# A change to a kernel

A Trainium2 kernel in raw Bass. Each change is traced through the code before it is run; then its result is given, and at the end why.

## The inputs

From the reference program:

~~~python
D_MODEL = 1024
BATCH = 1
SEQ = 256
DEPTH = 2
N_MIXERS = 2
ROPE_THETA = 500000.0
ROT_DIM = 16
Q_BLOCK = 128
NORM_EPS = 1e-6
NEG_INF = -1e30
DA_HEAD_DIM = 64
DA_V_DIM = 2 * DA_HEAD_DIM
DA_HEADS = D_MODEL // DA_V_DIM
NSA_HEAD_DIM = 64
NSA_HEADS = D_MODEL // NSA_HEAD_DIM
NSA_KV_GROUPS = 2
NSA_HEADS_PER_GROUP = NSA_HEADS // NSA_KV_GROUPS
NSA_CMP_BLOCK = 32
NSA_CMP_STRIDE = 16
NSA_CMP_HIDDEN = 4 * NSA_HEAD_DIM
NSA_SEL_BLOCK = 64
NSA_TOP_N = 16
NSA_WINDOW = 512
NSA_FORCE = 1e4
NSA_IN_DIM = NSA_HEADS * NSA_HEAD_DIM + 6 * NSA_KV_GROUPS * NSA_HEAD_DIM + 3 * NSA_HEADS
MOE_GROUPS = 4
MOE_EXPERTS_PER_GROUP = 8
MOE_EXPERTS = MOE_GROUPS * MOE_EXPERTS_PER_GROUP
MOE_TOP_K = 2
MOE_HIDDEN = D_MODEL // 4
GRID_W = 64
ROPE_THETA_2 = 10000.0
EPS = 1e-6
PLE_DIM = 256
MLA_HEADS = 8
MLA_Q_LORA = 256
MLA_KV_LORA = 128
MLA_NOPE = 64
MLA_ROPE = 32
MLA_V = 64
GLA_HEADS = 4
GLA_DK = 64
GLA_DV = 128
GLA_GATE_RANK = 16
GLA_GATE_NORM = 16.0
GLA_CHUNK = 64
def setup_inputs(seed=0):
    out = dict(first_inputs(seed))
    for name, value in second_inputs(seed + 1).items():
        if name != "x":
            out[name + "_2"] = value
    return out
def setup_inputs(seed=0):
    import zlib
    import numpy as np
    out = dict(_drawn_inputs(seed))
    spreads = {}
    factors = {'diff_lambda': 6.576,
     'diff_subln_g': 3.99,
     'nsa_cmp_pos': 8.0,
     'nsa_cmp_b1': 8.0,
     'moe_b_group': 8.0,
     'moe_b_expert': 6.658,
     'mla_q_norm_2': 8.0,
     'mla_kv_norm_2': 8.0,
     'gla_gate_w_fwd_2': 4.258,
     'gla_gate_b_fwd_2': 8.0,
     'gla_gate_w_bwd_2': 4.289,
     'gla_gate_b_bwd_2': 8.0,
     'gla_norm_2': 8.0,
     'gqa_q_norm_2': 8.0,
     'gqa_k_norm_2': 8.0,
     'ple_gate_b_2': 8.0}
    for name, (base, spread) in spreads.items():
        noise = np.random.default_rng([zlib.crc32(name.encode()), seed]).standard_normal(out[name].shape)
        drawn = base * np.exp(spread * noise) if base else spread * noise
        out[name] = __import__('jax').numpy.asarray(drawn.astype(out[name].dtype))
    for name, factor in factors.items():
        out[name] = (out[name] * factor).astype(out[name].dtype)
    return out
~~~

## The kernel

This version passes the check below. Parts that the changes do not touch are left out, as marked.

~~~python
import itertools
import math
from contextlib import ExitStack
import numpy as np
import concourse.bass as bass
from concourse import mybir
F32 = mybir.dt.float32
BF16 = mybir.dt.bfloat16
I32 = mybir.dt.int32
U32 = mybir.dt.uint32
ALU = mybir.AluOpType
ACT = mybir.ActivationFunctionType
AX = mybir.AxisListType.X
P = 128
T = 256
# ... lines 16 to 27 left out
NCMP = T // 16 - 1
# ... lines 29 to 40 left out
def _layout():
    at = 0
    for name, n in (("ident", P), ("ones", P), ("mean", P), ("before", P), ("inv_freq", 1),
# ... lines 44 to 46 left out
                    ("fold", 2 * NCMP), ("cmp_ok", TT * NCMP), ("cmp_bd", 2),
# ... lines 48 to 58 left out
ADA_STEP = {"diff": (0, 1, 2, 3, 7), "nsa": (1, 5, 9)}
ADA_X = {"diff": 0, "nsa": 6}
ADA_ROUTER = {0: 5, 1: 9}
def shape_constants():
# ... lines 63 to 89 left out
    own = np.array([E1_FIXED.index(e) if e in E1_FIXED else -1 for e in range(E1)])
# ... lines 91 to 114 left out
    put("fold", (i[:, None] % 32 == np.arange(2 * NCMP)[None, :]).astype(np.float32))
    end = np.arange(NCMP) * 16 + 31
    put("cmp_ok", np.concatenate([(end[None, :] <= (i + P * tt)[:, None]) for tt in range(TT)], 1).astype(np.float32))
    put("cmp_bd", ((i[:, None] % 32 // 16 == np.arange(2)[None, :]) & (i[:, None] % 16 < NCMP)).astype(np.float32))
# ... lines 119 to 122 left out
def program(nc, A, out):
    ctx = ExitStack()
    with ctx:
# ... lines 126 to 132 left out
        ps = ctx.enter_context(nc.psum_tensor("ps", [P, 8, 512], F32))
# ... lines 134 to 173 left out
        misc = sb("misc", [P, 64])
# ... lines 175 to 178 left out
        eps_col = misc[:, 63:64]
# ... lines 180 to 219 left out
        rstd, away = misc[:, 50:52], misc[:, 52:54]
# ... lines 221 to 304 left out
        ph["nsa"] = len(jobs)
# ... lines 306 to 334 left out
        sc_rows = sqb[:, 0:512].rearrange("p (g t) -> p g t", g=2)
# ... lines 336 to 347 left out
        job(A["nsa_cmp_w2"][0, 0], 2, 64, f,
            copy_to((lambda b: ps[0:64, b, 0:2 * NCMP].rearrange("p (g n) -> p g n", g=2), kcmp[0:64, :, 0, 0:NCMP]),
                    (lambda b: ps[64:P, b, 0:2 * NCMP].rearrange("p (g n) -> p g n", g=2), kcmp[64:P, :, 1, 0:NCMP])),
# ... lines 351 to 359 left out
        for _ in ADA_STEP["nsa"]:
# ... lines 361 to 409 left out
        for tt in range(TT):
# ... lines 411 to 467 left out
        phases = ["diff", "diff_out", "nsa", "nsa_out", "even", "even_out", "gate0", "value0", "odd", "odd_out",
# ... lines 469 to 520 left out
        for s in range(4):
            ropes.append((pair_dst(qT, s), 2, 0, P, SWAP_16, cd, sd, ("job", span["nsa"][s])))
# ... lines 523 to 535 left out
        r_end = len(ropes)
# ... lines 537 to 578 left out
        def step(kind, pairs, rows, first=True, last=True, out=None, scale=64 ** -0.5, coef=None, cmp=None):
            steps.append(dict(kind=kind, pairs=pairs, rows=rows, first=first, last=last, out=out, scale=scale,
                              coef=coef, cmp=cmp, causal=kind in ("diff", "nsa"), n=len(steps)))
# ... lines 582 to 584 left out
        for c in range(C):
            g = c // 4
            for i, w in enumerate("sw"):
                step("nsa", [(qT[r, c, :], kdup[w][r, g, :], [vsw[w][:, tt, 64 * g:64 * g + 64] for tt in range(TT)])
# ... lines 589 to 593 left out
        for c in range(C):
            kv = c // 2
            step("gqa", [(qT[r, c, :], kT[r, kv, :], [vo[:, tt, 64 * kv:64 * kv + 64] for tt in range(TT)])
                         for r in half_rows], half_rows, out=oT[:, c, :])
        st_span = {k: [x for x in steps if x["kind"] == k] for k in ("diff", "nsa", "mla", "gqa")}
        o_after, outs = {}, 0
        for k, xs in st_span.items():
            for x in xs:
# ... lines 602 to 604 left out
        o_user, users = {}, []
        for k, xs in st_span.items():
            for i, x in enumerate(xs):
                if k == "nsa" and i == 0:
                    o_user["pc"] = len(users)
# ... lines 610 to 612 left out
                o_user[x["n"]] = len(users) - 1
                if x["last"] and (at := i) in ADA_STEP.get(k, ()):
                    a = ADA_X[k] + ADA_STEP[k].index(at)
                    o_user["ada", a] = len(users)
                    users.append(("ada_evac", 1 + a + 1))
        first_step = {k: xs[0]["n"] for k, xs in st_span.items()}
        def ropes_needed(x):
            c = x["n"] - first_step[x["kind"]]
            return {"diff": 5 + c // 2, "nsa": r_even, "mla": r_even + 2 + c, "gqa": r_odd + max(4, 3 + c // 2)}[x["kind"]]
        def rope_bank(i):
            if i < r_end - 2:
                return 2 + i % 2
            return 6 if i == r_end - 2 else o_user[st_span["gqa"][1]["n"]] % 2
        soft = {k: [flat(hT)[:, 1024 * x:1024 * x + 1024] for x in range(2)] for k in ("diff", "nsa", "gqa")}
# ... lines 627 to 633 left out
        def stat(x, what):
            a = ("max", "bias", "sum", "coef").index(what)
# ... lines 636 to 647 left out
        gdec = [misc[:, 16 + 16 * d:32 + 16 * d].rearrange("p (a n) -> p a n", a=2) for d in range(2)]
# ... lines 649 to 675 left out
        def _(sp):
# ... lines 677 to 743 left out
            def load_experts2(l):
# ... lines 745 to 767 left out
                sp.wait_ge(S("v_done"), st_span[("mla", "gqa")[l]][-1]["n"] + 1)
# ... lines 769 to 800 left out
            load_jobs("nsa")
# ... lines 802 to 817 left out
        def _(pe):
# ... lines 819 to 821 left out
            def tr(dst, src, k=P):
                return nc.tensor.transpose(dst, src, ident[0:k, 0:k])
# ... lines 824 to 848 left out
            def rope(i):
                buf, n, r0, rows, rot, _, _, need = ropes[i]
                await_need(pe, need)
                if i >= r_odd + 2:
                    pe.wait_ge(S("rope_done"), i - 1)
                if i == r_end - 1:
                    await_need(pe, ("job", ph["odd_out"] - 1))
                rr = slice(r0, r0 + rows)
                mmul(ps[rr, rope_bank(i), 0:n * T], rot[rr, rr], buf[rr, :], start=True, stop=True)\
                    .then_inc(S("rope_mm"), 1)
# ... lines 859 to 870 left out
            def pn_spread(i):
                n, w = pns[i][0][0].shape[-1], pns[i][1].shape[-1]
                pe.wait_ge(S("pn_inv"), [i in b for b in pn_batch].index(True) + 1)
# ... lines 874 to 917 left out
            def turn_pair(n, a):
                pe.wait_ge(S(x_pair(n, a)[0]), x_pair(n, a)[1])
                for tt in range(TT):
                    for c in (2 * a, 2 * a + 1):
                        last = tr(ps[:, tok_bank(tt) + c // 4, P * (c % 4):P * (c % 4) + P], xT[:, c, P * tt:P * tt + P])
# ... lines 923 to 976 left out
            def ada_other(x):
                ada_part(ADA_FIRST + x, ps[:, o_bank(o_user["ada", x]), 0:T])
            def ada_columns(xs, banks):
                pe.wait_ge(S("ada_evac"), 1 + xs[-1] + 1)
                for i, x in enumerate(xs):
                    for h in range(2):
                        last = tr(ps[:, banks[i // 2], T * (i % 2) + P * h:T * (i % 2) + P * h + P],
                                  ada_rows[x][:, P * h:P * h + P])
                last.then_inc(S("modT_mm"), 1)
            def scores(x):
                n, b = x["n"], 2 + 2 * (x["n"] % 2)
                pe.wait_ge(S("rope_done"), ropes_needed(x))
                if x["kind"] == "mla":
                    pe.wait_ge(S("att_go"), 2)
                    await_need(pe, ("job", ev_kv + n - first_step["mla"]))
                if n >= 2:
                    pe.wait_ge(S("exp_done"), n - 1)
                if x["causal"]:
                    for u, (q, k, _) in enumerate(x["pairs"]):
                        mmul(ps[:, b + u, 0:P], q[:, 0:P], k[:, 0:P], start=True, stop=False, skip_group_check=True)
                    for u, (q, k, _) in enumerate(x["pairs"]):
                        mmul(ps[:, b + u, P:P + T], q[:, P:T], k, start=False, stop=False, skip_group_check=True)
                    for u in range(2):
                        for o0 in (0, T):
                            last = mmul(ps[:, b + u, o0:o0 + P], identb[:, :], trib[:, :], start=False,
                                        stop=o0 == T, skip_group_check=True)
                else:
                    for tt in range(TT):
                        for u, (q, k, _) in enumerate(x["pairs"]):
                            last = mmul(ps[:, b + u, T * tt:T * tt + T], q[:, P * tt:P * tt + P], k,
                                        start=True, stop=True, skip_group_check=True)
                last.then_inc(S("s_done"), 1)
            def attention(name):
                xs = st_span[name]
                ada = ADA_STEP.get(name, ())
                def transposes(x):
                    n, p = x["n"], p_of(x)
                    pe.wait_ge(S("p_ready"), n + 1)
                    if n == first_step["gqa"]:
                        pe.wait_ge(S("rope_done"), r_end - 1)
                        pe.wait_ge(S("pn_done"), 14)
                    if x["kind"] == "diff":
                        if n >= 2:
                            pe.wait_ge(S("pt_ready"), n - 1)
                        for i in range(3):
                            last = tr(ps[:, 6 + n % 2, P * i:P * i + P], p[:, 1, P * i:P * i + P])
                    else:
                        if n >= 1:
                            pe.wait_ge(S("pt_ready"), n)
                        for u in range(2):
                            for i, blk_ in enumerate([0, 1, 2] if x["causal"] else [0, 2, 1, 3]):
                                last = tr(ps[:, 6 + u, P * i:P * i + P], p[:, u, P * blk_:P * blk_ + P])
                    last.then_inc(S("t_done"), 1)
                def values(x):
                    n, pt = x["n"], pt_of(x)
                    user = o_user[n]
                    pe.wait_ge(S("pt_ready"), n + 1)
                    if n == first_step["gqa"] + 1:
                        pe.wait_ge(S("rope_done"), r_end)
                    b = o_bank(user) if x["first"] else user % 2
                    done = x["last"] and x["cmp"] is None
                    if x["kind"] == "diff":
                        v = x["pairs"][0][2]
                        for i, (tt, on) in enumerate(((0, 0), (1, 0), (1, 1))):
                            last = mmul(ps[:, b, P * tt:P * tt + P], pt[:, 0, P * i:P * i + P], v[on],
                                        start=on == 0, stop=on == tt, skip_group_check=True)
                    elif x["causal"]:
                        for u, r in enumerate(x["rows"]):
                            mmul(ps[r, b, 0:T], x["pairs"][u][2][0], pt[:, u, 0:T], start=x["first"], stop=False,
                                 skip_group_check=True)
                        for u, r in enumerate(x["rows"]):
                            last = mmul(ps[r, b, P:T], x["pairs"][u][2][1], pt[:, u, T:T + P], start=False, stop=done,
                                        skip_group_check=True)
                        if x["cmp"] is not None:
                            j, g = x["cmp"] % 4, x["cmp"] // 4
                            rr = slice(32 * j, 32 * j + 32)
                            if x["cmp"] == 0:
                                pe.wait_ge(S("pct_ready"), 1)
                                pe.wait_ge(S("vbd_ready"), 1)
                            last = mmul(ps[:, b, 0:T], vbd[rr, g, :, :].rearrange("p e d -> p (e d)"), PcT[rr, g, :],
                                        start=False, stop=True, skip_group_check=True)
                    else:
                        for i in range(2):
                            for u, r in enumerate(x["rows"]):
                                last = mmul(ps[r, b, 0:T], x["pairs"][u][2][i], pt[:, u, T * i:T * i + T],
                                            start=i == 0, stop=i == 1, skip_group_check=True)
# ... lines 1063 to 1081 stand in the diff
                        for g in range(2):
                            for tt in range(TT):
# ... lines 1084 to 1095 stand in the diff
            def turn_heads(s):
                pe.wait_ge(S("pn_done"), s + 1)
                if s >= 2:
                    pe.wait_ge(S("pn_sq"), s - 1)
                for h, tt in itertools.product(range(2), range(TT)):
                    at = P * (2 * s + h)
                    last = tr(ps[:, 6 + s % 2, T * h + P * tt:T * h + P * tt + P], h_tok[:, tt, at:at + P])
                last.then_inc(S("pn_mm"), 1)
            def rank_of(sel, n, m):
                pe.wait_ge(S("sel_ready"), m + 1)
                mmul(ps[:, 5, 0:n], K("before"), sel[:, 0, :], start=True, stop=True)
                mmul(ps[:, 5, 64:64 + n], K("ones"), sel[:, 0, :], start=True, stop=False)
                return mmul(ps[:, 5, 64:64 + n], K("before"), sel[:, 1, :], start=False, stop=True)
            def route1(m):
                ada_part(ADA_FIRST + ADA_ROUTER[m], ps[:, 0, 0:T])
                idle_products(1, 4)
                sel = rt_sel(E1)
                pe.wait_ge(S("sel_ready"), m + 1)
                mmul(ps[0:32, 4, 320:321], sel[:, 0, :], K("ones")[:, 0:1], start=True, stop=False)
                mmul(ps[0:32, 4, 320:321], sel[:, 1, :], K("ones")[:, 0:1], start=False, stop=True)\
                    .then_inc(S("blocks_mm"), 1)
                rank_of(sel, E1, m).then_inc(S("rank_mm"), 1)
                pe.wait_ge(S("blocks_ready"), 2 * m + 1)
                mmul(ps[:, 4, 64:96], rt_nblkB, K("before")[0:32, 0:32], start=True, stop=True)
# ... lines 1120 to 1128 left out
            def route2(m):
                pe.wait_ge(S("aff_ready"), m - 1)
                for tt in range(TT):
                    last = tr(ps[0:E2, 5, 256 + P * tt:256 + P * tt + P], affL[:, 0, tt, 0:E2])
# ... lines 1133 to 1135 left out
                for tt in range(TT):
                    last = tr(ps[:, 5, 128 + 16 * tt:144 + 16 * tt], rt_selT[:, P * tt:P * tt + P], k=E2)
# ... lines 1138 to 1147 left out
            def experts1(m):
# ... lines 1149 to 1167 left out
                def gate_up(g):
                    xs = xpair[(g - 1) // 2 % 2 if g else 1]
                    s0 = P * ((g - 1) % 2) if g else 0
                    pe.wait_ge(S("e1_xg_ready"), x0 + (min(g + 3, E1_HALVES) if g else 1))
                    for a in range(2):
# ... lines 1173 to 1175 left out
                        for k in range(C):
                            if g == 0 and a == 0 and k == 4:
                                pe.wait_ge(S("e1_xg_ready"), x0 + 2)
                            for j in range(4):
                                last = mmul(ps[32 * j:32 * j + 32, a, 0:ff], xs[:, k, s0 + 32 * j:s0 + 32 * j + 32],
# ... lines 1181 to 1193 left out
                def hidden_T(g):
                    pe.wait_ge(S("e1_hid"), g0 + g + 1)
                    for c in range(2):
                        last = tr(ps[:, 6, P * c:P * c + P], hid[:, c:ff:2])
# ... lines 1198 to 1231 left out
            def experts2(m):
                l = m - 2
                def slot_of(i, s):
                    if i == 0 and s in GUESTS:
                        g = GUESTS.index(s)
# ... lines 1237 to 1241 left out
                def turn_weights(i):
                    pe.wait_ge(S("DA_ready"), E2_GROUPS * l + i + 1)
                    for tt in range(TT):
                        last = tr(ps[:, 6, P * tt:P * tt + P], DAg[:, tt, :])
# ... lines 1246 to 1305 left out
                for i in range(E2_GROUPS):
                    n = E2_GROUPS * l + i + 1
                    if i:
                        turn_weights(i)
                        if i == 1:
                            pe.wait_ge(S("p_in"), 16 * (l + 1))
                            for k in range(2):
                                for tt in range(TT):
                                    last = tr(ps[:, 7, T * k + P * tt:T * k + P * tt + P], hT[:, tt, P * k:P * k + P])
# ... lines 1315 to 1318 left out
                    for c in range(C):
                        last = tr(ps[:, 4 + c // 4, P * (c % 4):P * (c % 4) + P], hid2[:, c:E2_FF:C])
# ... lines 1321 to 1367 left out
            def gla_scores():
                for d in range(2):
# ... lines 1370 to 1376 left out
                    for c in range(2):
                        for tt in range(TT):
                            last = tr(ps[:, 2 + d, T * tt + P * c:T * tt + P * c + P], kd[d][:, c, P * tt:P * tt + P])
# ... lines 1380 to 1413 left out
            for c in range(C):
                for tt in range(TT):
                    last = tr(ps[:, c // 2, T * (c % 2) + P * tt:T * (c % 2) + P * tt + P],
# ... lines 1417 to 1420 left out
            for a in range(3):
                last = tr(ps[:, 4, P * a:P * a + P], rowsA[:, a, :])
# ... lines 1423 to 1428 left out
            for b in range(2 * ADA_FIRST):
                last = tr(ps[:, 3, P * b:P * b + P], ada_rows01[:, P * b:P * b + P])
            last.then_inc(S("modT_mm"), 1)
            pe.wait_ge(S("spread_in"), 1)
            mmul(ps[:, 7, 0:1], K("ones", 1), misc[0:1, 8:9], start=True, stop=True).then_inc(S("spread_mm"), 1)
            project(span["diff"][:4])
            pe.wait_ge(S("consts_rest"), 16)
            project(span["diff"][4:10])
            for x in st_span["diff"][:2]:
                scores(x)
            project(span["diff"][10:])
            attention("diff")
            for s in range(4):
                turn_heads(s)
            ada_columns(range(0, 5), (2, 3, 4))
            pe.wait_ge(S("pn_sq"), 4)
            norm_router(1, "diff_out")
            route1(0)
            experts1(0)
            norm(2)
            project(range(ph["nsa"], nsa_w2))
            pe.wait_ge(S("proj_evac"), acts_before[nsa_w2])
            for t in range(2):
                for m in range(2):
                    for half in range(2):
# ... lines 1454 to 1459 stand in the diff
                for tt in range(TT):
                    last = tr(ps[:, 7, 256 * i + P * tt:256 * i + P * tt + P], kT[:, 4 + i, P * tt:P * tt + P])
            last.then_inc(S("vt_mm"), 1)
            pe.wait_ge(S("proj_evac"), acts_before[nsa_src["cmp"]] + 1)
            for c in range(C):
                r = 32 * (c % 4)
                last = mmul(ps[r:r + 32, 6, T * (c // 4):T * (c // 4) + T],
                            kcmp[:, c // 4, :, :].rearrange("p e n -> p (e n)"), qT[:, c, :], start=True, stop=True)
            last.then_inc(S("vt_mm"), 1)
            attention("nsa")
            pe.wait_ge(S("o_evac"), o_after["nsa"])
            ada_columns(range(6, 9), (2, 3))
            norm_router(3, "nsa_out")
            route1(1)
            experts1(1)
            norm(4)
            pe.wait_ge(S("kpe_in"), 16)
            project([ev_lr, ev_gq])
            gla_gates()
            project([ev_gk, ev_gv[0]])
            gla_sums()
            project([ev_gv[1]])
            gla_scores()
# ... lines 1483 to 1493 left out
            for x in st_span["mla"][:2]:
                scores(x)
# ... lines 1496 to 1505 left out
            def inside(s):
# ... lines 1507 to 1509 left out
                if s:
                    rope(r_odd + s)
            for s in range(4):
                project(span["odd"][2 + s:3 + s], lambda s=s: inside(s))
                pn_spread(9 + s)
                if s == 0:
                    rope(r_odd)
            for x in st_span["gqa"][:2]:
                scores(x)
            project(span["odd"][6:7])
            pn_sums(7)
            rope(r_odd + 4)
            project(span["odd"][7:8])
            pn_spread(13)
            attention("gqa")
            pe.wait_ge(S("o_evac"), o_after["gqa"])
# ... lines 1526 to 1529 left out
        def _(act):
# ... lines 1531 to 1549 left out
            def std(n):
                act.wait_ge(S("sq_mm"), plain(n) + 1)
                w = 64 if n else T
                func(st[:, 0:w], ps[:, 2, 0:w], ACT.Sqrt, bias=eps_col, scale=1.0 / D).then_inc(S("std_ready"), 1)
# ... lines 1554 to 1579 left out
            def pn_roots(b):
                act.wait_ge(S("pn_mm"), pn_batch[b][-1] + 1)
                for size in sorted({pns[i][2] for i in pn_batch[b]}):
# ... lines 1583 to 1585 left out
                    last = func(pn[:, cols], ps[:, 7, cols], ACT.Sqrt, bias=eps_col, scale=1.0 / size)
# ... lines 1587 to 1594 left out
            def exps(x):
                n, p, b = x["n"], p_of(x), 2 + 2 * (x["n"] % 2)
                act.wait_ge(S("nm_ready"), n + 1)
                if n >= 2:
                    act.wait_ge(S("t_done"), n - 1)
                for tt, cols in enumerate([slice(0, P), slice(P, P + T)] if x["causal"] else
                                          [slice(0, T), slice(T, 2 * T)]):
                    for u in range(2):
                        a = 2 * tt + u
                        last = func(p[:, u, cols], ps[:, b + u, cols], ACT.Exp, bias=stat(x, "bias")[:, a:a + 1],
                                    scale=x["scale"], accum_out=stat(x, "sum")[:, a:a + 1])
                last.then_inc(S("exp_done"), 1)
            def attention(name):
                xs = st_span[name]
                ada = ADA_STEP.get(name, ())
                def move(x):
                    n, pt = x["n"], pt_of(x)
                    act.wait_ge(S("t_done"), n + 1)
                    if n >= 2:
                        act.wait_ge(S("v_done"), n - 1)
                    if x["kind"] == "diff":
                        last = func(pt[:, 0, 0:384], ps[:, 6 + n % 2, 0:384], ACT.Copy)
                    elif x["causal"]:
                        last = func(pt[:, :, 0:384], ps[:, 6:8, 0:384], ACT.Copy)
                    else:
                        last = func(pt, ps[:, 6:8, :], ACT.Copy)
                    last.then_inc(S("pt_ready"), 1)
                def after(i):
                    if i in ada:
# ... lines 1624 to 1638 stand in the diff
                            .then_inc(S("pct_ready"), 1)
                    if i >= 3:
                        after(i - 3)
                    if name == "diff" and i >= 3:
                        head_squares(i - 3)
                if name == "diff":
                    func(misc[:, 54:55], eps_col, ACT.Sqrt)
                move(xs[-1])
                if name == "diff":
                    for h in range(5, 8):
                        last = head_squares(h)
                    link(last)
                    func(pn[:, 0:16], pn[:, 0:16], ACT.Sqrt, bias=eps_col, scale=1.0 / P).then_inc(S("pn_std"), 1)
                after(len(xs) - 3)
                after(len(xs) - 2)
                after(len(xs) - 1)
            def tokens(m, tt):
                if tt == 0:
                    act.wait_ge(S("tok_mm"), 2 * m + 2)
                    act.wait_ge(S("rstd_ready"), m + 1)
                rows = h_tokk[:, tt].rearrange("p k q -> p q k"), psf(tok_bank(tt), 2).rearrange("p (q k) -> p q k", k=C)
                if m < 2:
                    last = func(*rows, ACT.Copy, scale=rstd[:, tt:tt + 1])
# ... lines 1662 to 1665 left out
            def root(m):
                func(misc[:, 54:55], eps_col, ACT.Sqrt)
                act.wait_ge(S("max_ready"), 2 * m + 1)
                func(rstd, mean_var[:, :, 1], ACT.Sqrt, bias=eps_col).then_inc(S("sum_ready"), 1)
                func(misc[:, 57:58], eps_col, ACT.Exp)
            def route1(m):
                root(m)
                act.wait_ge(S("max_ready"), 2 * m + 2)
                for tt in range(TT):
                    last = func(rt_e[:, 4 * tt:4 * tt + 4], rt_lg[:, tt, 0:4], ACT.Exp, bias=rt_c[:, tt:tt + 1],
# ... lines 1676 to 1679 left out
                func(rt_c[:, 6:8], rt_c[:, 4:6], ACT.Exp).then_inc(S("e1_ready"), 1)
                tokens(m, 1)
                ada_row(ADA_ROUTER[m], 0)
            def route2(m):
                root(m)
                act.wait_ge(S("max_ready"), 2 * m + 2)
                for tt in range(TT):
                    last = func(affL[:, 0, tt, 0:E2], rt_lg[:, tt, 0:E2], ACT.Exp, bias=rt_c[:, tt:tt + 1],
# ... lines 1688 to 1757 left out
            def gla_gates():
# ... lines 1759 to 1761 left out
                func(lnb[0], lnb[0], ACT.Exp, scale=-1.0)
                link(func(lnb[1], lnb[1], ACT.Exp, scale=-1.0))
                for d in range(2):
                    func(lnb[d], lnb[d], ACT.Ln, bias=1.0).then_inc(S("ln_ready"), 1)
            def gla_decays():
                for d in range(2):
                    act.wait_ge(S("cum_mm"), d + 1)
                    func(gE[d][0], ps[:, 6 + d, :], ACT.Exp, scale=1.0 / 16.0)
                    func(gE[d][1], ps[:, 6 + d, :], ACT.Exp, scale=-1.0 / 16.0).then_inc(S("e_ready"), 1)
                for d in range(2):
                    act.wait_ge(S("diff_ready"), d + 1)
                    func(gE[d][2], gE[d][2], ACT.Exp, scale=1.0 / 16.0).then_inc(S("el_ready"), 1)
# ... lines 1774 to 1809 left out
            func(misc[0:1, 4:6], misc[0:1, 2:4], ACT.Exp).then_inc(S("lam_exp"), 1)
# ... lines 1811 to 1817 left out
            evacuate(span["diff"][4:10])
            for x in st_span["diff"][:2]:
                exps(x)
            evacuate(span["diff"][10:])
            attention("diff")
            for s in range(4):
                act.wait_ge(S("pn_mm"), s + 1)
                func(pair_dst(qT, s), ps[:, 6 + s % 2, :], ACT.Copy, scale=coef[:, 2:3]).then_inc(S("pn_sq"), 1)
            route1(0)
            experts1(0)
            norm(2)
            evacuate(range(ph["nsa"], nsa_w2))
            act.wait_ge(S("hsum_mm"), 1)
            act.wait_ge(S("zeroed"), 2)
            for m in range(2):
                func(gh[:, m, :], ps[:, 6, 32 * m:32 * m + 30], ACT.Gelu_apprx_tanh, bias=col("nsa_cmp_b1", m))
            for m in range(2):
                for g in range(2):
                    src = ps[:, 6, 64 + 32 * m + NCMP * g:64 + 32 * m + NCMP * g + NCMP]
                    last = func(gh8[:, m, g, :, 0:NCMP],
                                src.rearrange("p (o n) -> p o n", o=1).to_broadcast([P, 8, NCMP]),
                                ACT.Gelu_apprx_tanh, bias=col("nsa_cmp_b1", 2 + m))
            last.then_inc(S("gelu"), 1)
# ... lines 1841 to 1848 stand in the diff
            norm(4)
            evacuate([ev_lr, ev_gq])
            gla_gates()
            evacuate([ev_gk, ev_gv[0]])
            gla_decays()
            evacuate([ev_gv[1], ev_ckv, ev_cq])
            pn_square(4)
            pn_square(5)
            evacuate([ev_gr[0]])
            pn_square(6)
            pn_square(7)
            pn_roots(1)
            evacuate([ev_gr[1]])
            evacuate(range(ev_uq, ev_kv + 2))
            exps(st_span["mla"][0])
            evacuate(range(ev_kv + 2, ev_kv + 4))
            exps(st_span["mla"][1])
            evacuate(range(ev_kv + 4, ph["even_out"]))
            attention("mla")
            route2(2)
            experts2(2)
            norm(6)
            evacuate(span["odd"][0:1])
# ... lines 1872 to 1878 left out
            for x in st_span["gqa"][:2]:
                exps(x)
            evacuate(span["odd"][6:7])
            pn_roots(7)
            func(misc[:, 57:58], eps_col, ACT.Exp)
            evacuate(span["odd"][7:8])
            attention("gqa")
            route2(3)
            experts2(3)
            func(misc[:, 54:55], eps_col, ACT.Sqrt)
            act.wait_ge(S("var_ready"), 1)
            func(rstd, mean_var[:, :, 1], ACT.Sqrt, bias=eps_col).then_inc(S("std_ready"), 1)
        @block.vector
        def _(dve):
# ... lines 1893 to 2029 left out
            def neg_max(x):
                n, b, m = x["n"], 2 + 2 * (x["n"] % 2), stat(x, "max")
                dve.wait_ge(S("s_done"), n + 1)
                if x["causal"]:
                    V.tensor_reduce(m[:, 0:2], ps[:, b:b + 2, 0:P], AX, ALU.max)
                    link(V.tensor_reduce(m[:, 2:4], ps[:, b:b + 2, P:P + T], AX, ALU.max))
                else:
                    link(V.tensor_reduce(m.rearrange("p (t u) -> p u t", t=TT),
                                         ps[:, b:b + 2, :].rearrange("p u (t n) -> p u t n", t=TT), AX, ALU.max))
                V.tensor_scalar(stat(x, "bias"), m, -x["scale"], None, ALU.mult).then_inc(S("nm_ready"), 1)
            def normalise(x):
                p, r = p_of(x), stat(x, "coef")
                dve.wait_ge(S("exp_done"), x["n"] + 1)
                link(V.reciprocal(r, stat(x, "sum")))
                if x["kind"] == "diff":
                    link(V.tensor_tensor(r[:, 1:4:2], r[:, 1:4:2], coef[:, 0:2], ALU.mult))
                    for tt, cols in enumerate((slice(0, P), slice(P, P + T))):
                        last = V.tensor_scalar(p[:, 0, cols], p[:, 0, cols], r[:, 2 * tt:2 * tt + 1], None, ALU.mult)
                    link(last)
                    for tt, cols in enumerate((slice(0, P), slice(P, P + T))):
                        last = V.scalar_tensor_tensor(p[:, 1, cols], p[:, 1, cols], r[:, 2 * tt + 1:2 * tt + 2],
                                                      p[:, 0, cols], ALU.mult, ALU.add)
                else:
                    if x["coef"] is not None:
                        r3 = r.rearrange("p (t u) -> p t u", t=TT)
                        link(V.tensor_tensor(r3, r3, x["coef"], ALU.mult))
                    for tt, cols in enumerate((slice(0, P), slice(P, P + T)) if x["causal"] else
                                              (slice(0, T), slice(T, 2 * T))):
                        w = cols.stop - cols.start
                        rb = r[:, 2 * tt:2 * tt + 2].rearrange("p (u o) -> p u o", o=1).to_broadcast([P, 2, w])
                        last = V.tensor_tensor(p[:, :, cols], p[:, :, cols], rb, ALU.mult)
                last.then_inc(S("p_ready"), 1)
            def attention(name, compress=None, weigh=None, turn=None):
                xs = st_span[name]
                def outputs(x):
                    if x["last"]:
                        dve.wait_ge(S("v_done"), x["n"] + 1)
                        src = ps[:, o_user[x["n"]] % 2, 0:T]
                        if x["kind"] == "diff":
# ... lines 2069 to 2086 stand in the diff
                    outputs(x)
                dve.wait_ge(S("o_evac"), o_after[name])
            def residual(name, m=None, gate=None):
                for j in span[name]:
                    if gate is not None and j == span[name][0]:
                        router_weights(gate)
                    if m is not None and j == span[name][3]:
                        half_moments(m, 0)
                    s, r = jobs[j]["evac"], res_no[j]
                    dve.wait_ge(S(finished(j)[0]), finished(j)[1])
                    if gate is not None:
                        for a in range(2):
                            c = 2 * s + a
                            last = V.scalar_tensor_tensor(xT[:, c, :], ps[:, j % 2, T * a:T * a + T],
                                                          mod[:, gate, 16 + c:17 + c], xT[:, c, :], ALU.mult, ALU.add)
                    else:
                        last = V.scalar_tensor_tensor(pair_dst(xT, s), pair_dst(xT, s), ALPHA, ps[:, j % 2, :],
                                                      ALU.mult, ALU.add)
                    last.then_inc(S("res_evac"), 1)
                dve.wait_ge(S("res_evac"), r + 1)
            def route1(m):
                for_sel = rt_sel(E1)
                link(V.memset(rt_g8[:, :, :], -NEG))
                deviation(m)
# ... lines 2111 to 2405 left out
            V.memset(eps_col, EPS)
# ... lines 2407 to 2409 left out
            V.tensor_scalar(trib[:, :], K("before"), -NEG, None, ALU.mult)
# ... lines 2411 to 2414 left out
            V.tensor_reduce(misc[0:1, 2:4], pr, AX, ALU.add).then_inc(S("lam_part"), 1)
# ... lines 2416 to 2431 left out
            V.memset(misc[:, 59:60], 0.0).then_inc(S("ang_ready"), 1)
# ... lines 2433 to 2436 left out
            link(V.tensor_tensor(misc[0:1, 8:9], misc[0:1, 5:6], misc[0:1, 4:5], ALU.subtract))
            V.tensor_scalar(misc[0:1, 8:9], misc[0:1, 8:9], -LAMBDA_INIT, None, ALU.add).then_inc(S("spread_in"), 1)
            ada_vectors(0, 0, ADA_FIRST, ps[:, 3, :], 1)
            modulation(0)
            V.memset(misc[:, 55:56], 0.0).then_inc(S("gain_ready"), 1)
# ... lines 2442 to 2448 left out
            def begin(name):
                neg_max(st_span[name][0])
                neg_max(st_span[name][1])
                normalise(st_span[name][0])
# ... lines 2453 to 2463 left out
            ada_vectors(1, 0, 1, ps[:, 4, 0:T], 2)
            modulation(1)
            spread_chunks(1)
            residual("diff_out", 0, gate=0)
            route1(0)
            experts1(0)
            norm(2)
            ropes_until(r_even)
            V.memset(blk[:, :, :, 2 * NCMP:32], 0.0)
            V.memset(rt[:, 512:1024], 0.0)
            V.memset(PC[:, :, :, NCMP:16], 0.0)
            V.memset(kcmp, 0.0).then_inc(S("zeroed"), 1)
            dve.wait_ge(S("proj_evac"), acts_before[nsa_src["c1"]] + 1)
            for t in range(2):
                for g in range(2):
                    kc = kcp[t][:, g, :]
                    win = bass.AP(kc.tensor, kc.offset, [list(kc.ap[0]), [1, 16], [8, NCMP]])
                    last = V.tensor_tensor(blk[:, t, :, NCMP * g:NCMP * g + NCMP], win,
                                           colsA[:, 2, 16 * t:16 * t + 16].rearrange("p (j o) -> p j o", o=1)
                                           .to_broadcast([P, 16, NCMP]), ALU.add)
            last.then_inc(S("blk_ready"), 1)
            link(V.tensor_scalar(rt[:, 400:430], K("cmp_ok"), NEG, -NEG, ALU.mult, ALU.add))
            neg = rt[:, 400:430].rearrange("p (a o n) -> p a o n", a=TT, o=1)
# ... lines 2487 to 2492 stand in the diff
                last = V.tensor_tensor(vbd[:, g, :, :], vbd[:, g, :, :], bd, ALU.mult)
            last.then_inc(S("vbd_ready"), 1)
            dve.wait_ge(S("vt_ready"), 1)
            V.memset(misc[:, 58:59], 0.0).then_inc(S("att_go"), 1)
            def mask_compressed():
                dve.wait_ge(S("sc_mm"), 1)
                for tt in range(TT):
                    s = ps[:, 7, T * tt:T * tt + T].rearrange("p (h n) -> p h n", h=16)[:, :, 0:NCMP]
                    last = V.tensor_tensor(PCn[:, tt, :, :], s, neg[:, tt].to_broadcast([P, 16, NCMP]), ALU.add)
                link(last)
                link(V.tensor_reduce(rt[:, 440:472], PCf, AX, ALU.max))
                V.tensor_tensor(PCf, PCf, rt[:, 440:472].rearrange("p (h o) -> p h o", o=1).to_broadcast([P, 32, NCMP]),
                                ALU.subtract).then_inc(S("sc_sub"), 1)
            def weigh_compressed():
                dve.wait_ge(S("sc_exp"), 1)
                for tt in range(TT):
                    last = V.tensor_tensor(PCn[:, tt, :, :], PCn[:, tt, :, :], okb[:, tt].to_broadcast([P, 16, NCMP]),
                                           ALU.mult)
                link(last)
                link(V.tensor_reduce(rt[:, 440:472], PCf, AX, ALU.add))
                link(V.tensor_scalar(rt[:, 440:472], rt[:, 440:472], 1e-30, None, ALU.max))
                link(V.reciprocal(rt[:, 480:512], rt[:, 440:472]))
                link(V.tensor_tensor(rt[:, 480:512].rearrange("p (a h) -> p a h", a=TT),
                                     rt[:, 480:512].rearrange("p (a h) -> p a h", a=TT), gates[:, :, 0:48:3], ALU.mult))
                V.tensor_tensor(PCf, PCf, rt[:, 480:512].rearrange("p (h o) -> p h o", o=1)
                                .to_broadcast([P, 32, NCMP]), ALU.mult).then_inc(S("pc_ready"), 1)
            attention("nsa", mask_compressed, weigh_compressed)
            ada_vectors(1, 2, 3, psf(2, 2)[:, 0:3 * T], 4)
            modulation(3)
            spread_chunks(3)
            residual("nsa_out", 1, gate=1)
            route1(1)
            experts1(1)
            V.memset(rt[0:64, 0:T], 1.0)
# ... lines 2527 to 2536 left out
            V.memset(misc[:, 58:59], 0.0).then_inc(S("att_go"), 1)
# ... lines 2538 to 2552 left out
            begin("gqa")
            pn_inverse(7)
            ropes_until(r_end - 1)
            partition_norm(13)
            def last_rope():
                ropes_until(r_end)
                V.memset(misc[:, 58:59], 0.0).then_inc(S("att_go"), 1)
            attention("gqa", turn=last_rope)
# ... lines 2561 to 2587 left out
~~~

## The check

Each version is built for the chip and then run in the instruction-level simulator with its race detector on. The run must end, and the outputs must be finite and agree with the reference within bounds. A version can fail by a data race, a semaphore race, a deadlock, NaN or inf, wrong values, a read of memory that it has not written, or a refusal by the build. The simulator fills memory that was never written with NaN and refuses most reads of bytes that still belong to an earlier tile. The race detector takes semaphore waits and drains, with what follows from them, as order. Queue order serves between TensorE's matmuls and transposes, except in the row-tile case below; on another engine it does not order a compute instruction's write after an earlier compute instruction's read, whatever the distance. It also counts as data races, when nothing orders them, two engines on one PSUM bank and 32-partition quadrant, reads included; two matmuls from different row tiles of one tiling mode into one bank and quadrant; and two Pool instructions in which different Q7 cores both read or both write the same 16 partitions, the cores being counted from each operand's start partition. A wait on an engine's compute instruction covers its earlier compute instructions. Most reads of SBUF or PSUM bytes last written under another tensor's name are refused, padding included.

## Change 1, to the kernel above

~~~diff
--- before.py
+++ after.py
@@ -1063,19 +1063,23 @@
                     last.then_inc(S("v_done"), 1)
                 if name == "nsa":
                     pe.wait_ge(S("att_go"), 1)
-                    scores(xs[0])
                     pe.wait_ge(S("vt_ready"), 2)
                     for tt in range(TT):
                         for g in range(2):
                             last = tr(ps[:, 7, T * tt + P * g:T * tt + P * g + P], sc_rows[:, g, P * tt:P * tt + P])
                     last.then_inc(S("sc_mm"), 1)
-                    scores(xs[1])
                 else:
                     await_need(pe, ("job", ph[{"diff": "diff_out", "mla": "even_out", "gqa": "odd_out"}[name]] - 1))
                 for i, x in enumerate(xs):
                     if i + 2 < len(xs):
                         scores(xs[i + 2])
                     transposes(x)
+                    if name == "gqa" and i == 1:
+                        rope(r_end - 1)
+                    if i >= 1:
+                        values(xs[i - 1])
+                        if i - 1 in ada:
+                            ada_other(ADA_X[name] + ada.index(i - 1))
                     if name == "nsa" and i == 1:
                         pe.wait_ge(S("pc_ready"), 1)
                         b = o_bank(o_user["pc"])
@@ -1084,12 +1088,6 @@
                                 last = tr(ps[:, b, T * g + P * tt:T * g + P * tt + P],
                                           PC[:, tt, 8 * g:8 * g + 8, :].rearrange("p h n -> p (h n)"))
                         last.then_inc(S("pct_mm"), 1)
-                    if name == "gqa" and i == 1:
-                        rope(r_end - 1)
-                    if i >= 1:
-                        values(xs[i - 1])
-                        if i - 1 in ada:
-                            ada_other(ADA_X[name] + ada.index(i - 1))
                 values(xs[-1])
                 if len(xs) - 1 in ada:
                     ada_other(ADA_X[name] + ada.index(len(xs) - 1))
@@ -1454,6 +1452,8 @@
                         last = mmul(ps[:, 6, 32 * (2 * t + m):32 * (2 * t + m) + 30], hpart[:, t, half, P * m:P * m + P],
                                     K("fold"), start=(half == 0), stop=(half == 1))
             last.then_inc(S("hsum_mm"), 1)
+            for x in st_span["nsa"][:2]:
+                scores(x)
             project(range(nsa_w2, ph["nsa_out"]))
             pe.wait_ge(S("rope_done"), r_even)
             for i in range(2):
@@ -1624,15 +1624,15 @@
                         x = ADA_X[name] + ada.index(i)
                         ada_row(x, o_user["ada", x] % 2)
                 for i, x in enumerate(xs):
-                    if name == "nsa" or i >= 2:
+                    if i >= 2:
                         exps(x)
-                    if name == "nsa" and i == 0:
+                    if i >= 1:
+                        move(xs[i - 1])
+                    if name == "nsa" and i == 1:
                         act.wait_ge(S("sc_sub"), 1)
                         for tt in range(TT):
                             last = func(PC[:, tt, :, 0:NCMP], PC[:, tt, :, 0:NCMP], ACT.Exp, scale=0.125)
                         last.then_inc(S("sc_exp"), 1)
-                    if i >= 1:
-                        move(xs[i - 1])
                     if name == "nsa" and i == 2:
                         act.wait_ge(S("pct_mm"), 1)
                         func(PcT.rearrange("p g t -> p (g t)"), ps[:, o_user["pc"] % 2, :], ACT.Copy)\
@@ -1841,8 +1841,11 @@
             evacuate(range(nsa_w2, ph["nsa_out"]))
             act.wait_ge(S("vt_mm"), 1)
             func(vt[:, 0:512], ps[:, 7, :], ACT.Copy).then_inc(S("vt_ready"), 1)
+            func(misc[:, 57:58], eps_col, ACT.Exp)
+            exps(st_span["nsa"][0])
             act.wait_ge(S("vt_mm"), 2)
             func(sc_rows.rearrange("p g t -> p (g t)"), ps[:, 6, :], ACT.Copy).then_inc(S("vt_ready"), 1)
+            exps(st_span["nsa"][1])
             attention("nsa")
             route1(1)
             experts1(1)
@@ -2069,18 +2072,18 @@
                             src = src.rearrange("p (a d) -> p a d", a=TT)
                         V.tensor_copy(x["out"], src).then_inc(S("o_evac"), 1)
                 if compress:
-                    neg_max(xs[0])
+                    normalise(xs[0])
                     compress()
-                    neg_max(xs[1])
                 for i, x in enumerate(xs):
-                    if compress or i:
+                    if i:
                         normalise(x)
+                    if weigh and i == 1:
+                        neg_max(xs[2])
+                        weigh()
                     if i >= 2:
                         outputs(xs[i - 2])
-                    if i + 2 < len(xs):
+                    if i + 2 < len(xs) and not (weigh and i == 0):
                         neg_max(xs[i + 2])
-                    if weigh and i == 0:
-                        weigh()
                     if turn and i == 1:
                         turn()
                 for x in xs[-2:]:
@@ -2487,6 +2490,8 @@
             okb = K("cmp_ok").rearrange("p (a o n) -> p a o n", a=TT, o=1)
             PCn = PC[:, :, :, 0:NCMP]
             PCf = PCn.rearrange("p a h n -> p (a h) n")
+            for x in st_span["nsa"][:2]:
+                neg_max(x)
             dve.wait_ge(S("proj_evac"), acts_before[nsa_src["cmp"]] + 1)
             bd = K("cmp_bd").rearrange("p (e o) -> p e o", o=1).to_broadcast([P, 2, 64])
             for g in range(2):
~~~

### Trace

1. The diff, in order.
 - PE `attention`: the nsa prologue loses `scores(xs[0])` and `scores(xs[1])`. The `pc` transposes now come after `rope` and `values(xs[i - 1])`.
 - PE main: `scores` of nsa steps 0 and 1 moves up to just after `hsum_mm`. It touches banks 2-5 and `s_done`.
 - ACT `attention`: nsa steps 0 and 1 lose their `exps` in the loop, and the compressed exponentials move from i=0 to i=1, after `move(xs[0])`.
 - ACT main: adds a dummy Exp into `misc[:, 57:58]`, `exps` of step 0 before the `sc_rows` copy, and `exps` of step 1 after it.
 - DVE `attention`: `normalise(xs[0])` runs before `compress()`, both `neg_max` calls leave, and `neg_max(xs[2])` and `weigh()` move to i=1.
 - DVE main: `neg_max` of nsa steps 0 and 1 runs before the `cmp` wait.

2. Numbers. `DA_HEADS` is 8 and `ADA_STEP["diff"]` ends at 7, so diff has 8 steps (n = 0..7). The nsa steps start at n = 8: xs[0] is 8, xs[1] is 9, xs[2] is 10.

3. Early scores on PE: are operands and banks ready? `b = 2 + 2 * (x["n"] % 2)` gives banks 2,3 for n=8 and 4,5 for n=9. The waits are `rope_done` at `r_even` and `exp_done` at 7 and 8, all from the diff phase. Could a rope still have to be issued by the later `project`, making this a hang? The `hsum` products read `hpart` after `proj_evac` at `acts_before[nsa_w2]`. Compressed hidden products come from `blk`, which DVE fills after `ropes_until(r_even)`, so the ropes appear to be finished. The job list is left out. In any case `scores` itself waits for `r_even`, so no rope product remains for banks 2,3.

4. The removed ordering on `att_go`: the scores no longer follow `pe.wait_ge(S("att_go"), 1)`. DVE's printed work just before that signal concerns `blk`, `neg`, `vbd` and `vt_ready`, none of which the score products read. The `sc_rows` transposes still wait on it.

5. Does `exps` overwrite something live? For nsa, `soft` holds the 1024-column halves of `hT`, presumably where `p_of` puts p; the `p_of` line is left out. ACT issues `evacuate(range(nsa_w2, ph["nsa_out"]))` first, and its printed place is after every projection of the phase. `exps` waits `nm_ready` 9 and `t_done` 7. DVE supplies `nm_ready` 9 from the moved `neg_max`, which waits `s_done` 9 from the moved scores. That closes with no cycle. The dummy Exp repeats an instruction already in `root`, with `eps_col` written at the start.

6. Moved `neg_max` on DVE: it reads banks 2-5 after `s_done` 9 and 10. The place of `stat` is left out. Its next DVE wait, `proj_evac` for `cmp`, needs PE's project, which follows the scores, so nothing cycles.

7. `normalise(xs[0])` before `compress()`. It waits `exp_done` 9, scales p, and its last instruction does `then_inc(S("p_ready"), 1)`, making `p_ready` 9. Only after that does `mask_compressed` wait `sc_mm` 1 and read `ps[:, 7, T * tt:T * tt + T]` for tt = 0 and 1, the whole of bank 7.

8. Who writes bank 7 next? PE runs the `sc_rows` transposes into `ps[:, 7, ...]`, increments `sc_mm`, and enters the loop at i=0. `scores(xs[2])` has n=10: it waits `exp_done` 9, which ACT's `exps` of n=8 gave, and writes banks 2,3. Then comes `transposes(xs[0])`: `p_ready` at n+1 = 9, and, as n >= 1, `pt_ready` at 8. It writes `ps[:, 6 + u, P * i:P * i + P]` for u = 0 and 1 and three blocks, so bank 7 columns 0-383 on all 128 partitions.

9. Does any wait put the DVE read of bank 7 before that write?
 - `p_ready` 9 now comes from an instruction issued before `mask_compressed`, so it says nothing about that read.
 - `pt_ready` 8 is the last diff `move`.
 - `exp_done` 9 is ACT's step 0, also before the read.
 - `vt_ready` 2 is the `sc_rows` copy out of bank 6.
 - `sc_sub`, which follows the read, is awaited only by ACT at i=1, after `move(xs[0])`. That move itself needs `t_done` 9 from these very transposes.

 So nothing orders them. In the old code `normalise(xs[0])` came in the loop after `compress()`, so `p_ready` 9 covered the bank-7 read; the swap removed exactly that order.

10. Could timing or the queue save it? The two are on different engines. `mask_compressed` can start only once `sc_mm` is up, and PE is by then free to go through three score groups and into the transposes, with `p_ready` 9 reachable even earlier. PE writing bank 7 while DVE reads it is a bank conflict on every quadrant; the Trainium skill's PSUM page says the hardware neither arbitrates nor stalls on this, and that a semaphore guard per bank and quadrant is needed. Two unordered accesses are a data race even where the timing happens to separate them.

11. Bank 6 in the same transposes: its reader is ACT's `sc_rows` copy, ordered by `vt_ready` 2. That half is covered.

12. Remaining loops, for a hang that would be met first.
 - DVE at i=1: `normalise(xs[1])` needs `exp_done` 10 (ACT, before its loop); `neg_max(xs[2])` needs `s_done` 11 (PE at i=0); `weigh` needs `sc_exp`.
 - ACT at i=1: `move(xs[0])` needs `t_done` 9, then `sc_sub`, which DVE gives before its loop.
 - PE at i=1: `scores(xs[3])` needs `exp_done` 10, the transposes need `p_ready` 10 and `pt_ready` 9, `values(xs[0])` needs `pt_ready` 9, then `pc_ready`.
 - ACT at i=2: `exps(xs[2])` needs `nm_ready` 11, `move(xs[1])` needs `t_done` 10, then `pct_mm`.

 Every wait is fed by an earlier step, so there is no deadlock.

13. The moved `pc` transposes use `o_bank(o_user["pc"])`, a bank other than the one `xs[0]` takes next in the user list. `values(xs[1])`, which may read `PcT`, comes at i=2 and waits `pct_ready`. No second fault is visible there.

14. Weighing. The early scores, early exponentials and later weighting hold on the printed lines. The bank-7 conflict between `transposes(xs[0])` on PE and `mask_compressed` on DVE lies on every schedule, as no wait chain joins them. The race detector should report it before any wrong compressed score reaches an output. Forecast: a data race on PSUM bank 7.

Verdict before the run: it fails with a data race (chance of passing: 4 in 100).

### Result

The version failed with a data race.

~~~text
PsumBankConflict: PSUM bank conflict (core 0): PE WRITE(ps) and the earlier DVE READ(ps) both use PSUM bank 7, partitions 0-31, and nothing orders them: the earlier instruction is DVE instruction #402 and engine PE is only synchronized with DVE instructions through #400.
Prior Instruction I-14978 : DVE TensorTensor out=[dt.float32@vt_set+768:[[2048, 128], [16, 16], [1, 15]]] in=[dt.float32@ps_set+3840:[[4096, 128], [16, 16], [1, 15]], dt.float32@rt_set+415:[[1100, 128], [0, 16], [1, 15]]] op=AluOpType.add  update:S[dve_chain]++1
Current Instruction I-7142 :  PE Matmult out=[dt.float32@ps_set+3584:[[4096, 128], [1, 128]]] in=[dt.float32@cst_set:[[2745, 128], [1, 128]], dt.float32@hT_set+512:[[2048, 128], [1, 128]]] start_tensor_calc=True stop_tensor_calc=True is_transpose=True tile_size=(128, 128) tile_position=(0, 0) 
~~~

## Trying a fix

Steps 7 to 9 found this. PE's write at `ps_set+3584` (7 x 512) is the first bank-7 transpose of nsa step 0; DVE #402, reading `ps_set+3840`, is `mask_compressed` for tt = 1, and `p_ready` reaches only #400. PE can await `sc_sub` before those transposes; `normalise(xs[0])` can stay early.

~~~diff
--- before.py
+++ after.py
@@ -1074,4 +1074,6 @@
                     if i + 2 < len(xs):
                         scores(xs[i + 2])
+                    if name == "nsa" and i == 0:
+                        pe.wait_ge(S("sc_sub"), 1)
                     transposes(x)
                     if name == "gqa" and i == 1:
~~~

`sc_sub` rises on DVE's subtract, after both bank-7 reads, so the wait covers #402 and its predecessor. It cannot close a cycle: DVE needs `exp_done` 9, which ACT gives before its loop, and `sc_mm`, which PE gives before its own. The semaphore rises once, so a second waiter is harmless. The remaining risk is a fault hidden behind this one, in the left-out `pt_of`, `o_bank` or user list, now that `values(xs[0])` precedes the `pc` transposes. Chance of passing: 86 in 100.

The patched version passed the check.

The run confirms the cure in the simulator; the patched version was not run on a chip. The wait on `sc_sub` asks slightly more than the reads alone need, and gives up the overlap of `transposes(xs[0])` with `mask_compressed`. The early scores, early exponentials, early `normalise(xs[0])` and later `weigh()` all stay. No other printed place needs mending.

## Why change 1 failed

The deciding rule is in the message and the skill's PSUM page: two engines on one bank and quadrant collide, and nothing in hardware arbitrates. Before the change, `normalise(xs[0])` came in the loop, after `compress()`, so the `p_ready` that PE awaited also covered the read.

A chip could raise `PSUM_COLLISION` or read overwritten scores; not run.

The trace in hindsight. The forecast was right, by the true cause. Step 9 decided it: `p_ready` 9 "now comes from an instruction issued before `mask_compressed`", and none of PE's other waits covers the read.

Step 7 is false in "the whole of bank 7": the slice `[:, :, 0:NCMP]` with NCMP = 15 reads 2·16·15 = 480 of the 512 columns. The conflict is counted by bank and quadrant, so the unread columns do not matter. Step 10 speaks of "three score groups"; if calls are meant, only one, `scores(xs[2])`, stands between `sc_mm` and these transposes. The conflict does not depend on the count.

Step 3 is false in "all from the diff phase": the `exp_done` counts are, but `rope_done` at `r_even` needs ropes that wait for jobs of `span["nsa"]`, which DVE finishes in `ropes_until(r_even)` after `norm(2)`.

Steps 3 and 5 leaned on left-out lines for the ropes and `p_of`; step 13 did so for the bank order. The patched version keeps the early scores, early exponentials and later `weigh()`, so its run settles those doubts for the simulator.

To carry over. When an instruction that signals a semaphore is moved ahead of a PSUM access on the same engine, list what that signal used to cover, and check whether the waiting engine's next access to the same bank and quadrant, read or write, is still ordered after it.
